# A change to a kernel

A Trainium2 kernel in raw Bass. Each change is traced through the code before it is run; then its result is given, and at the end why.

## The inputs

From the reference program:

~~~python
D_MODEL = 1024
BATCH = 1
SEQ = 256
DEPTH = 2
DEC_BATCH = 8
DEC_SEQ = 8
PAST_LEN = 2048
PAGE_SIZE = 128
N_META = 16
MIX_WIDTH = D_MODEL
POOL_WIDTH = MIX_WIDTH // 2
CONV_WIDTH = MIX_WIDTH - POOL_WIDTH
POOL_WINDOWS = (2, 4, 8, 16)
N_POOL_GROUPS = len(POOL_WINDOWS)
POOL_GROUP = POOL_WIDTH // N_POOL_GROUPS
POOL_BUF = max(POOL_WINDOWS) - 1
CONV_KERNEL = 31
CONV_BUF = CONV_KERNEL - 1
IN_COLS = POOL_WIDTH + 2 * CONV_WIDTH
D_FF = ((8 * D_MODEL // 3 + 255) // 256) * 256
N_EXPERTS = 8
TOP_K = 2
EXPERT_FF = 7 * D_MODEL // 2
N_DENSE = (DEPTH + 1) // 2
N_MOE = DEPTH // 2
RMS_EPS = 1e-6
LN_EPS = 1e-5
kernel_name = 'hybrid_pool_conformer_conv_decoder_step'
_drawn_inputs = setup_inputs
def setup_inputs(seed: int = 0) -> dict:
    key = jax.random.key(seed)
    ks = jax.random.split(key, 24)
    f32 = jnp.float32
    def nrm(k, shape, scale):
        return jax.random.normal(k, shape, f32) * scale
    return {
        'x_prompt': nrm(ks[0], (BATCH, SEQ, D_MODEL), 1.0),
        'x_sample': nrm(ks[1], (DEC_BATCH, DEC_SEQ, D_MODEL), 1.0),
        'state_pool': nrm(ks[2], (DEPTH, DEC_BATCH, POOL_BUF, POOL_WIDTH), 1.0),
        'state_conv': nrm(ks[3], (DEPTH, DEC_BATCH, CONV_BUF, CONV_WIDTH), 0.5),
        'meta_tokens': nrm(ks[4], (N_META, D_MODEL), 1.0),
        'norm1_g': 1.0 + nrm(ks[5], (DEPTH, D_MODEL), 0.02),
        'w_in': nrm(ks[6], (DEPTH, D_MODEL, IN_COLS), D_MODEL ** -0.5),
        'pool_w': nrm(ks[7], (DEPTH, N_POOL_GROUPS, POOL_GROUP, POOL_GROUP), POOL_GROUP ** -0.5),
        'pool_scale': 1.0 + nrm(ks[8], (DEPTH, POOL_WIDTH), 0.02),
        'conv_dw_w': nrm(ks[9], (DEPTH, CONV_KERNEL, CONV_WIDTH), CONV_KERNEL ** -0.5),
        'conv_dw_b': nrm(ks[10], (DEPTH, CONV_WIDTH), 0.02),
        'conv_ln_g': 1.0 + nrm(ks[11], (DEPTH, CONV_WIDTH), 0.02),
        'conv_ln_b': nrm(ks[12], (DEPTH, CONV_WIDTH), 0.02),
        'conv_pw_w': nrm(ks[13], (DEPTH, CONV_WIDTH, CONV_WIDTH), CONV_WIDTH ** -0.5),
        'w_out': nrm(ks[14], (DEPTH, MIX_WIDTH, D_MODEL), MIX_WIDTH ** -0.5),
        'norm2_g': 1.0 + nrm(ks[15], (DEPTH, D_MODEL), 0.02),
        'ffn_w_gate': nrm(ks[16], (N_DENSE, D_MODEL, D_FF), D_MODEL ** -0.5),
        'ffn_w_up': nrm(ks[17], (N_DENSE, D_MODEL, D_FF), D_MODEL ** -0.5),
        'ffn_w_down': nrm(ks[18], (N_DENSE, D_FF, D_MODEL), D_FF ** -0.5),
        'router_w': nrm(ks[19], (N_MOE, D_MODEL, N_EXPERTS), D_MODEL ** -0.5),
        'moe_w_gate': nrm(ks[20], (N_MOE, N_EXPERTS, D_MODEL, EXPERT_FF), D_MODEL ** -0.5),
        'moe_w_up': nrm(ks[21], (N_MOE, N_EXPERTS, D_MODEL, EXPERT_FF), D_MODEL ** -0.5),
        'moe_w_down': nrm(ks[22], (N_MOE, N_EXPERTS, EXPERT_FF, D_MODEL), EXPERT_FF ** -0.5),
        'final_norm_g': 1.0 + nrm(ks[23], (D_MODEL,), 0.02),
    }
def setup_inputs(seed=0):
    import zlib
    import numpy as np
    out = dict(_drawn_inputs(seed))
    spreads = {}
    factors = {}
    for name, (base, spread) in spreads.items():
        noise = np.random.default_rng([zlib.crc32(name.encode()), seed]).standard_normal(out[name].shape)
        drawn = base * np.exp(spread * noise) if base else spread * noise
        out[name] = jnp.asarray(drawn.astype(out[name].dtype))
    for name, factor in factors.items():
        out[name] = (out[name] * factor).astype(out[name].dtype)
    return out
~~~

## The kernel

This version passes the check below. Parts that the changes do not touch are left out, as marked.

~~~python
from contextlib import ExitStack
import concourse.bass as bass
from concourse import mybir
F32 = mybir.dt.float32
F32R = mybir.dt.float32r
I32 = mybir.dt.int32
U32 = mybir.dt.uint32
ALU = mybir.AluOpType
ACT = mybir.ActivationFunctionType
ds = bass.ds
P = 128
MM_BANKS = 6
# ... lines 13 to 16 left out
def hybrid_trunk(nc, x_prompt, x_sample, state_pool, state_conv, meta_tokens, norm1_g, w_in, pool_w,
# ... lines 18 to 20 left out
    D = x_prompt.shape[2]
    SEQ, META = x_prompt.shape[1], meta_tokens.shape[0]
    DB, DS = x_sample.shape[0], x_sample.shape[1]
# ... lines 24 to 30 left out
    EF = moe_w_gate.shape[3]
    KD = D // P
    TP = META + SEQ
    T = TP + DB * DS
    TT = T // 3
# ... lines 36 to 40 left out
    PSEG, CSEG = PB + TP, CB + TP
    PS1, CS1 = PB + DS, CB + DS
    PEXT, CEXT = PSEG + DB * PS1, CSEG + DB * CS1
# ... lines 44 to 61 left out
    NJ = EF // 512
    ES = 6 * NJ
    assert ES % RAW == 0
    NSEL = NE + 6
    def gate_slot(j):
        return 0 if j == 0 else 6 * j - 2
    def up_slot(j):
        return gate_slot(j) + 2
    def down_slot(j):
        return 6 * j + 8 if j < NJ - 1 else 6 * j + 4
# ... lines 72 to 93 left out
    with ExitStack() as ctx:
        def sem(name):
            return ctx.enter_context(nc.semaphore(name))
        def sb(name, shape, dt=F32, at=ctx):
            return at.enter_context(nc.sbuf_tensor(name, shape, dt))
# ... lines 99 to 102 left out
        ident = sb("ident", [P, P])
        ones = sb("ones", [P, P])
        before = sb("before", [P, P])
# ... lines 106 to 121 left out
        tap_hi = sb("tap_hi", [P, L * KC * TAPS], F32R, dense)
        tap_lo = sb("tap_lo", [P, L * KC * TAPS], F32, dense)
        x_hi = sb("x_hi", [P, KD, T], F32R, dense)
        x_lo = sb("x_lo", [P, KD, T], F32R, dense)
        rstd = sb("rstd", [P, T], F32, dense)
        scratch = sb("scratch", [P, 4, T], F32, dense)
        nrm_a, nrm_t = scratch[:, 0, :], scratch[:, 1, :]
        sqs, sq = scratch[:, 2, :], scratch[:, 3, :]
        mixer = ExitStack()
        m_hi = sb("m_hi", [P, KD, T], F32R, mixer)
        m_lo = sb("m_lo", [P, KD, T], F32R, mixer)
        pool_ext = sb("pool_ext", [P, NG, PEXT], F32, mixer)
        win_sum = sb("win_sum", [P, 2, PEXT], F32, mixer)
        conv_ext = sb("conv_ext", [P, KC, CEXT], F32, mixer)
        y = sb("y", [P, KC, T], F32, mixer)
        z = sb("z", [P, 4, T], F32, mixer)
        y_pool = sb("y_pool", [P, NG, T], F32, mixer)
        mixer.close()
        spread_in = scratch[0:TT, 0, :]
        e_hi = m_hi[:, KC:, :].rearrange("p k t -> p (k t)")[:, 0:3 * CSEG].rearrange("p (c t) -> p c t", c=3)
        e_lo = m_lo[:, KC:, :].rearrange("p k t -> p (k t)")[:, 0:3 * CSEG].rearrange("p (c t) -> p c t", c=3)
        ffn = ExitStack()
        f_hi = sb("f_hi", [P, NFT, T], F32R, ffn)
        f_lo = sb("f_lo", [P, NFT, T], F32R, ffn)
        gs, us = scratch[:, 0:2, :], scratch[:, 2:4, :]
        ffn.close()
        first = ExitStack()
        x_tok = sb("x_tok", [TT, 3, D], F32, first)
        par_rows = sb("par_rows", [64, P], F32, first)
        dw_rows = sb("dw_rows", [TAPS, L, CW], F32, first)
        first.close()
        dense.close()
# ... lines 154 to 160 stand in the diff
        xg_lo = sb("xg_lo", [P, KD, P], F32R, moe)
        act_s = sb("act_s", [P, 512], F32, moe)
        act_f = sb("act_f", [P, 512], F32, moe)
        ft_hi = sb("ft_hi", [P, 4, P], F32R, moe)
        ft_lo = sb("ft_lo", [P, 4, P], F32R, moe)
        o_hi = sb("o_hi", [P, D], F32R, moe)
        o_lo = sb("o_lo", [P, D], F32R, moe)
        sel = sb("sel", [TT, 3, P], F32R, moe)
        sel_t = sb("sel_t", [P, T], F32R, moe)
        slot_gate = sb("slot_gate", [P, 1], F32, moe)
        lg = sb("lg", [TT, 3, NE], F32, moe)
        top = sb("top", [TT, 3, 8], F32, moe)
        top_i = sb("top_i", [TT, 3, 8], U32, moe)
        top_f = sb("top_f", [TT, 3, 2], F32, moe)
        gt = sb("gt", [TT, 3, 4], F32, moe)
        hot1 = sb("hot1", [TT, 3, NE], F32, moe)
        hot2 = sb("hot2", [TT, 3, NE], F32, moe)
        hot = sb("hot", [TT, 3, NE], F32, moe)
        gates = sb("gates", [TT, 3, 2, NE], F32, moe)
        posm = sb("posm", [TT, 3, NE], F32, moe)
        posc = sb("posc", [TT, 3, 2, NE], F32, moe)
        POS = sb("POS", [TT, 3, NSEL], F32, moe)
        GT = sb("GT", [TT, 3, NSEL], F32, moe)
        cnt = sb("cnt", [P, NE], F32, moe)
        over = sb("over", [P, 2, NE], F32, moe)
        n_chunks = sb("n_chunks", [P, NE], F32, moe)
        key = sb("key", [P, 2, NE], F32, moe)
        pick = sb("pick", [P, 6, 2 * NE], F32, moe)
        prod = sb("prod", [P, 6, 2 * NE], F32, moe)
        key_sum = sb("key_sum", [P, 1], F32, moe)
        prod3 = sb("prod3", [TT, 3, 2 * NE], F32, moe)
        eids_f = sb("eids_f", [P, 8], F32, moe)
        table_load = sb("table_load", [1, 1], F32, moe)
        eids = sb("eids", [P, 8], I32, moe)
        ps = ctx.enter_context(nc.psum_tensor("ps", [P, 8, 512], F32))
        SUM_BANK, TOKEN_SUMS = ps[:, 6, 0:T], ps[0:TT, 7, 0:3]
        G_, U_, T_, X0, X1, X2 = (ps[:, i, :] for i in (0, 1, 2, 5, 6, 7))
        D_ = ps[:, 3:5, :]
        landed = [sem(f"landed{i}") for i in range(RAW)]
        hi_done, lo_done, w_used = sem("hi_done"), sem("lo_done"), sem("w_used")
        mm_done, evac = sem("mm_done"), sem("evac")
        consts = sem("consts")
        x_landed, par_landed, past_landed = sem("x_landed"), sem("par_landed"), sem("past_landed")
        x_hi_done, x_lo_done = sem("x_hi_done"), sem("x_lo_done")
        sq_ready, sums_done, sums_read = sem("sq_ready"), sem("sums_done"), sem("sums_read")
        ext_zero = sem("ext_zero")
        z_scaled, tanh_done, v_done = sem("z_scaled"), sem("tanh_done"), sem("v_done")
        pooled, pooled_hi, pooled_lo = sem("pooled"), sem("pooled_hi"), sem("pooled_lo")
        m_hi_done = sem("m_hi_done")
        e_hi_done, e_lo_done, y_ready = sem("e_hi_done"), sem("e_lo_done"), sem("y_ready")
        pool_lo_done = sem("pool_lo_done")
        tap_hi_done, tap_lo_done = sem("tap_hi_done"), sem("tap_lo_done")
        diag_hi_done, diag_lo_done, factors_done = sem("diag_hi_done"), sem("diag_lo_done"), sem("factors_done")
        ln_centred, ln_sq = sem("ln_centred"), sem("ln_sq")
        ln_scaled, ln_act, ln_lo = sem("ln_scaled"), sem("ln_act"), sem("ln_lo")
        sq_pair, sq_sum = sem("sq_pair"), sem("sq_sum")
        packed = sem("packed")
        rw_landed, conv_step = sem("rw_landed"), sem("conv_step")
        gate_scaled, silu_done = sem("gate_scaled"), sem("silu_done")
        f_ready, f_hi_done, f_lo_done = sem("f_ready"), sem("f_hi_done"), sem("f_lo_done")
        state_stored = sem("state_stored")
        gb_landed, hn_sq = sem("gb_landed"), sem("hn_sq")
        rwg_done, logits_done, hot_done, ranks_done = sem("rwg_done"), sem("logits_done"), sem("hot_done"), sem("ranks_done")
        gap_done, exp_done, hn_done, hn_hi_done, hn_lo_done = (sem(n) for n in ("gap_done", "exp_done", "hn_done", "hn_hi_done", "hn_lo_done"))
        tok_rstd = sem("tok_rstd")
        routed, extra_done = sem("routed"), sem("extra_done")
        top_done, route_step = sem("top_done"), sem("route_step")
        sel_ready, gather_done, xg_hi_done, xg_lo_done = (sem(n) for n in ("sel_ready", "gather_done", "xg_hi_done", "xg_lo_done"))
# ... lines 229 to 234 stand in the diff
        def h_group(i, k):
            return GROUP[[("x", k), ("wout", 0, k), ("down", k)][i]] + 1
        def token_pieces():
            out = []
            for name, start, n in (("meta", 0, META), ("prompt", META, SEQ), ("sample", TP, DB * DS)):
                at = start
                while at < start + n:
                    m = min(start + n, (at // TT + 1) * TT) - at
                    out.append((at // TT, at % TT, m, name, at - start))
                    at += m
            return out
        PIECES = token_pieces()
        SRC = {"meta": meta_tokens, "prompt": x_prompt[0], "sample": x_sample.rearrange("a b d -> (a b) d")}
        DST = {"prompt": y_prompt[0], "sample": y_sample.rearrange("a b d -> (a b) d")}
        def samples(ap):
            return ap.rearrange("p (b t) -> p b t", b=DB)
        def state_dsts(l):
            return [(pool_s[l].rearrange("b r d -> (b r) d"), DB * PB),
                    (conv_s[l, 0:HB].rearrange("b r d -> (b r) d"), DB * PB),
                    (conv_s[l, HB:DB].rearrange("b r d -> (b r) d"), DB * PB),
                    (pool_p[l, 0], PB), (conv_p[l, 0], CB)]
        SUMS = {name: i for i, name in enumerate(
            [("norm", 0), ("spread norm", 0), ("mean", 0), ("var", 0), ("spread var", 0), ("norm", 1),
             ("norm", 2), ("spread norm", 2), ("mean", 1), ("var", 1), ("spread var", 1)])}
        def raw_slot(i):
            return raw[:, i % RAW, :]
        def blk(w, k0, nk, c0, nc_):
            return w[k0 * P:(k0 + nk) * P, c0:c0 + nc_].rearrange("(k p) n -> p k n", p=P), nk, nc_
        def dense_slots():
            out = []
            for l in range(L):
                out += [blk(w_in[l], 0, KD, 256 * s, 256) for s in WIN_ORDER[:5]]
# ... lines 267 to 271 left out
                if l == 0:
# ... lines 273 to 275 left out
                    for c, parts in enumerate(DOWN_PARTS):
# ... lines 277 to 326 left out
        for j in range(NJ):
            PASS_USED[gate_slot(j) + 1] = (g_done, NJ, j + 1)
            PASS_USED[up_slot(j) + 1] = (u_done, NJ, j + 1)
        PASS_USED[down_slot(NJ - 1) + 1] = (d_done, 1, 2)
# ... lines 331 to 344 left out
        def split_hi_dense(act, n):
            r, hi, lo = parts(n, slot_size(n))
            if is_diag(n):
# ... lines 348 to 354 left out
                for j in range(taps):
                    at = (l * KC + c) * TAPS + a + j
                    nc.scalar.activation(lo[:, j * P:(j + 1) * P], ident[:], ACT.Copy, scale=tap_lo[:, at:at + 1]
# ... lines 358 to 362 left out
            nc.scalar.activation(hi, r, ACT.Copy).then_inc(hi_done, 1)
# ... lines 364 to 373 left out
        def split_hi_pass(act, p, i):
# ... lines 375 to 378 left out
            nc.scalar.activation(hi, r, ACT.Copy).then_inc(hi_done, 1)
# ... lines 380 to 385 left out
        def _(sp):
# ... lines 387 to 390 left out
            for n, (src, nk, ncol) in enumerate(SLOTS):
# ... lines 392 to 396 left out
                sp.dma_start(dst, src).then_inc(landed[n % RAW], 16)
            def load_expert(p, e):
                for j in range(NJ):
                    todo = [(gate_slot(j) + i, moe_w_gate, i, j) for i in (0, 1)]
                    todo += [(up_slot(j) + i, moe_w_up, i, j) for i in (0, 1)]
                    for jj in ([j - 1] if j else []) + ([j] if j == NJ - 1 else []):
                        todo += [(down_slot(jj) + i, moe_w_down, i, jj) for i in (0, 1)]
                    for i, w, half, jj in todo:
# ... lines 405 to 407 left out
                        if w is moe_w_down:
                            src = we[:, (4 * jj + 2 * half) * P:(4 * jj + 2 * half + 2) * P, :]
                            src = src.rearrange("a (k p) n -> p (a k) n", p=P)
                            dst = raw_slot(n).rearrange("p (k n) -> p k n", k=2)
                        else:
                            src = we[:, 4 * half * P:4 * (half + 1) * P, 512 * jj:512 * (jj + 1)]
                            src = src.rearrange("a (k p) n -> p (a k) n", p=P)
                            dst = raw_slot(n).rearrange("p (k n) -> p k n", k=4)
                        sp.dma_start(dst, src).then_inc(landed[n % RAW], 16)
# ... lines 417 to 434 left out
        def _(pool):
# ... lines 436 to 440 left out
            link(nc.gpsimd.memset(ident[:], 0.0))
            link(nc.gpsimd.affine_select(out=ident[:], in_=ident[:], compare_op=ALU.not_equal, fill=1.0,
# ... lines 443 to 465 left out
            def diagonals(l, k):
# ... lines 467 to 472 left out
                nc.gpsimd.tensor_tensor(
                    w_hi[:, n % SPLIT, 0:taps * P].rearrange("p (k n) -> p k n", k=taps),
                    ident[:].unsqueeze(1).broadcast_to([P, taps, P]),
                    tap_hi[:, at:at + taps].bitcast(F32).unsqueeze(2).broadcast_to([P, taps, P]), ALU.mult
                ).then_inc(diag_hi_done, 1)
            def mixer_layer(l):
# ... lines 479 to 494 left out
                for g in POOL_ORDER:
# ... lines 496 to 501 left out
                    src, shift = pool_ext[:, g, :], 1
                    for s in range(g + 1):
                        dst = win_sum[:, s % 2, :]
                        lo = 2 * shift - 1
                        link(nc.gpsimd.tensor_tensor(dst[:, lo:PEXT], src[:, lo:PEXT],
                                                     src[:, lo - shift:PEXT - shift], ALU.add))
                        src, shift = dst, 2 * shift
                    mean, win = win_sum[:, (g + 1) % 2, :], WINDOWS[g]
                    link(nc.gpsimd.tensor_scalar(mean[:, PB:PEXT], src[:, PB:PEXT], 1.0 / win, 0.0,
                                                 ALU.mult, ALU.add))
                    link(nc.gpsimd.tensor_tensor(mean[:, PB:PB + win - 1], src[:, PB:PB + win - 1],
# ... lines 513 to 528 left out
                else:
                    pool.wait_ge(mm_done, GROUP[("pool", 1, POOL_ORDER[-1])] + 1)
                    for i, g in enumerate((norm2_g[1:2, :], final_norm_g.rearrange("(a d) -> a d", a=1))):
                        pool.dma_start(gb[:, i, :], g.broadcast_to([TT, D])
# ... lines 533 to 535 left out
                    for t in range(3):
                        pool.wait_ge(hn_sq, 6)
                        nc.gpsimd.tensor_tensor(hn[:, t, :], yt[:, t, :], gb[:, 0, :], ALU.mult).then_inc(hn_done, 1)
                for i, (dst, rows) in enumerate(state_dsts(l)):
# ... lines 540 to 550 left out
            pool.wait_ge(routed, 1)
# ... lines 552 to 573 left out
            for i in range(6):
                for src, dst in ((posc, POS), (gates, GT)):
                    for t in range(3):
                        link(nc.gpsimd.tensor_tensor(prod3[:, t, :], src[:, t].rearrange("p c e -> p (c e)"),
# ... lines 578 to 593 left out
        def split_hi_gu(act, i, s):
# ... lines 595 to 597 left out
            nc.scalar.activation(hi, r, ACT.Copy).then_inc(hi_done, 1)
# ... lines 599 to 603 left out
        def _(act):
# ... lines 605 to 612 left out
            def x_hi_parts(i, l, which, ks=range(KD)):
                for k in ks:
# ... lines 615 to 617 left out
                    nc.scalar.activation(x_hi[:, k, :], h[:, k, :], ACT.Copy, scale=col(l, which, k)
                                         ).then_inc(x_hi_done, 1)
            def mixer_layer(l):
                b = MIX_BASE[l]
                if l == 0:
                    x_hi_parts(0, 0, NG1)
                    nc.scalar.activation(tap_hi[:], params[:, 64:], ACT.Copy).then_inc(tap_hi_done, 1)
                split_to(b + 2)
                for half in (0, 1):
                    split_to(b + (S_DIAG if half else 3))
                    for i in (0, 1):
                        c = 2 * half + i
# ... lines 630 to 633 left out
                    for q, c in enumerate(PE_TILES):
                        if c // 2 == half:
                            act.wait_ge(v_done, 8 * l + 2 * c + 1)
                            nc.scalar.activation(e_hi[:, q, :], conv_ext[:, c, 0:CSEG], ACT.Copy
                                                 ).then_inc(e_hi_done, 1)
                def pooled_high(g):
                    q = POOL_ORDER.index(g)
                    act.wait_ge(pooled, NG * l + q + 1)
                    nc.scalar.activation(pooled_at(g)[0], y_pool[:, g, :], ACT.Copy).then_inc(pooled_hi, 1)
                def m_high(name, k, scale):
                    act.wait_ge(mm_done, GROUP[name] + 1)
                    nc.scalar.activation(m_hi[:, k, :], ps[:, GROUP[name] % MM_BANKS, 0:T], ACT.Copy, scale=scale
# ... lines 646 to 654 left out
                for c in range(KC):
# ... lines 656 to 662 left out
                    nc.scalar.activation(x_hi[:, c, :], z[:, c, :], ACT.Copy).then_inc(ln_act, 1)
# ... lines 664 to 679 left out
            def gate_up(i, uu, split):
# ... lines 681 to 686 left out
                for x in (0, 1):
                    act.wait_ge(f_ready, u * 2 + (x + 1))
                    nc.scalar.activation(f_hi[:, ds(u * 2 + x, 1), :], us[:, x:x + 1, :], ACT.Copy
                                         ).then_inc(f_hi_done, 1)
            with act.Fori(0, LOOPS) as i:
                for uu in range(3):
                    gate_up(i, uu, lambda s, i=i: split_hi_gu(act, i, s))
            split_at[0] = FFN_BASE + 6 * LOOPS + 2
            for uu in range(FU - 3 * LOOPS):
                gate_up(LOOPS, uu, lambda s: split_to(FFN_BASE + 6 * LOOPS + s))
            n = DOWN_BASE
            for c, ks in enumerate(DOWN_PARTS):
                for _ in ks:
                    split_to(n + 2)
                    n += 1
                x_hi_parts(2, 1, NG1, (2 * c, 2 * c + 1))
            mixer_layer(1)
            def token_squares(tiles, ready, done):
                for t, i in tiles:
                    ready(t, i)
                    q = 3 * i + t
                    nc.scalar.activation(hn[:, q // 2, 512 * (q % 2):512 * (q % 2 + 1)], yt[:, t, 512 * i:512 * (i + 1)],
                                         ACT.Square, accum_out=nt[0:TT, t, 2 + i:3 + i]).then_inc(done, 1)
            token_squares([(t, i) for i in (0, 1) for t in range(3)],
                          lambda t, i: act.wait_ge(evac, GROUP[("htok", t, i)] + 1), hn_sq)
            act.wait_ge(evac, GROUP[("state", 1, 0)])
            for i, (_, rows) in enumerate(state_dsts(1)):
                q = GROUP[("state", 1, i)]
                act.wait_ge(mm_done, q + 1)
                nc.scalar.activation(state_io[0:rows, i, :], ps[0:rows, q % MM_BANKS, :], ACT.Copy).then_inc(evac, 1)
            act.wait_ge(tok_rstd, 1)
            for t in range(3):
                act.wait_ge(hn_done, t + 1)
                nc.scalar.activation(hn_hi[:, t, :], hn[:, t, :], ACT.Copy, scale=nt[0:TT, t, 1:2]).then_inc(hn_hi_done, 1)
# ... lines 721 to 730 stand in the diff
                act.wait_ge(comb_read, p * 6 + 1)
                for i in (0, 1):
                    nc.scalar.activation(o_hi[:, 512 * i:512 * (i + 1)], D_[:, i, :], ACT.Copy, scale=slot_gate[:, 0:1]
                                         ).then_inc(o_hi_done, 1)
            def expert_pass(p):
                def after(i):
                    for j in range(NJ):
                        c = p * NJ + j
                        if i == gate_slot(j) + 1:
                            act.wait_ge(g_done, c + 1)
                            act.wait_ge(e_f, c + 1)
                            nc.scalar.activation(act_s[:], G_, ACT.Silu).then_inc(e_silu, 1)
                        if i == (up_slot(0) + 1 if j == 0 else down_slot(j - 1) + 1):
                            act.wait_ge(t_done, c + 2)
                            nc.scalar.activation(ft_hi[:], T_.rearrange("p (k s) -> p k s", k=4), ACT.Copy
# ... lines 746 to 751 stand in the diff
                    if i == 0:
# ... lines 753 to 758 stand in the diff
            n_over = act.value_load(eids[0:1, 6:7], min_val=0, max_val=5)
            with act.If(n_over > 0):
                with act.Fori(0, n_over) as i:
                    expert_pass(i + NE)
                act.nop()
            n_pass = n_over + NE
            out_hi(n_pass)
            token_squares([(t, i) for t in range(3) for i in (0, 1)],
                          lambda t, i: act.wait_ge(comb_read, n_pass * 6 + (2 * t + i + 2)), fin_sq)
        @block.vector
        def _(dve):
            split_to, split_at = splitter(dve, split_lo_dense)
            step = [0]
            def link(ins):
                step[0] += 1
                ins.then_inc(dve_step, 1)
                dve.wait_ge(dve_step, step[0])
            def bank(name):
                return ps[:, GROUP[name] % MM_BANKS, :]
            def made(name):
                dve.wait_ge(mm_done, GROUP[name] + 1)
            def rsqrt(a, yy, tt):
                link(nc.vector.tensor_scalar(yy.bitcast(I32), a.bitcast(I32), 1, None, ALU.logical_shift_right))
                link(nc.vector.tensor_scalar(yy.bitcast(I32), yy.bitcast(I32), -1.0, RSQRT_SEED, ALU.mult, ALU.add))
                for _ in range(3):
                    link(nc.vector.tensor_tensor(tt, yy, yy, ALU.mult))
                    link(nc.vector.scalar_tensor_tensor(tt, tt, -0.5, a, ALU.mult, ALU.mult))
                    link(nc.vector.scalar_tensor_tensor(yy, tt, 1.5, yy, ALU.add, ALU.mult))
            def rstd_from_sum(name, n, eps):
                dve.wait_ge(sums_done, SUMS[name] + 1)
                link(nc.vector.tensor_scalar(nrm_a, SUM_BANK, 1.0 / n, eps, ALU.mult, ALU.add))
                dve.sem_inc(sums_read, 1)
                rsqrt(nrm_a, rstd[:], nrm_t)
            def rstd_by_token(name, n, eps):
# ... lines 793 to 796 left out
                nc.vector.tensor_tensor(spread_in.rearrange("p (t n) -> p t n", t=3),
                                        ident[0:TT, 0:TT].unsqueeze(1).broadcast_to([TT, 3, TT]),
# ... lines 799 to 814 left out
            def mixer_layer(l):
                b = MIX_BASE[l]
                def conv(chains, taps):
                    for j in taps:
                        for c, pr in chains:
                            if pr:
                                src, dst = conv_ext[:, c, j:j + TP], y[:, c, 0:TP]
                            else:
                                src = samples(conv_ext[:, c, CSEG:CEXT])[:, :, j:j + DS]
                                dst = samples(y[:, c, TP:T])
                            if j == (PE_TAPS[-1] if pr and c == PE_TILES[-1] else 0):
                                ins = nc.vector.tensor_scalar(dst, src, tap(l, c, j), col(l, DWB, c), ALU.mult, ALU.add)
                            else:
                                dve.wait_ge(conv_step, conv_n[0] - len(chains) + 1)
                                ins = nc.vector.scalar_tensor_tensor(dst, src, tap(l, c, j), dst, ALU.mult, ALU.add)
# ... lines 830 to 844 left out
                rstd_by_token(("norm", 2 * l), D, 1e-6)
# ... lines 846 to 849 left out
                for half in (0, 1):
                    s0 = 2 * half
                    split_to(b + s0 + 2)
                    if half:
# ... lines 854 to 860 left out
                    if half:
# ... lines 862 to 868 left out
                    if half == 0:
# ... lines 870 to 881 left out
                    for i in (0, 1):
                        c = 2 * half + i
# ... lines 884 to 889 left out
                    dve.wait_ge(v_done, 8 * l + 4 * (half + 1))
                    dve.wait_ge(evac, GROUP[("past_conv", l, 1)] + 1)
                    for q, c in enumerate(PE_TILES):
                        if c // 2 == half:
# ... lines 894 to 926 left out
                def m_low(name, k, scale=None):
                    dve.wait_ge(m_hi_done, KD * l + M_ORDER.index(k) + 1)
                    src, hi = bank(name)[:, 0:T], m_hi[:, k, :].bitcast(F32)
                    ins = (nc.vector.tensor_tensor(m_lo[:, k, :], src, hi, ALU.subtract) if scale is None else
                           nc.vector.scalar_tensor_tensor(m_lo[:, k, :], src, scale, hi, ALU.mult, ALU.subtract))
# ... lines 932 to 991 left out
                if l == 0:
                    for i, (_, rows) in enumerate(state_dsts(0)):
# ... lines 994 to 998 left out
            rstd_from_sum(("norm", 1), D, 1e-6)
# ... lines 1000 to 1027 left out
            for c, ks in enumerate(DOWN_PARTS):
# ... lines 1029 to 1040 left out
            def rstd_tokens():
                link(nc.vector.tensor_tensor(nt[0:TT, :, 3], nt[0:TT, :, 3], nt[0:TT, :, 2], ALU.add))
                link(nc.vector.tensor_scalar(nt[0:TT, :, 0], nt[0:TT, :, 3], 1.0 / D, 1e-6, ALU.mult, ALU.add))
# ... lines 1044 to 1070 left out
            def hn_low(t):
                dve.wait_ge(hn_hi_done, t + 1)
                nc.vector.scalar_tensor_tensor(hn_lo[:, t, :], hn[:, t, :], nt[0:TT, t, 1:2], hn_hi[:, t, :].bitcast(F32),
                                               ALU.mult, ALU.subtract).then_inc(hn_lo_done, 1)
            hn_low(0)
            hn_low(1)
            dve.wait_ge(ranks_done, 1)
            link(nc.vector.scalar_tensor_tensor(posm[:].rearrange("p t e -> p (t e)"), ps[0:TT, 7, 0:3 * NE], 1.0,
                                                hot[:].rearrange("p t e -> p (t e)"), ALU.add, ALU.mult))
            link(nc.vector.tensor_scalar(posm[:], posm[:], -1.0, None, ALU.add))
            link(nc.vector.tensor_copy(POS[:, :, 0:NE], posm[:]))
            def select(p):
                for t in range(3):
                    nc.vector.tensor_scalar(sel[:, t, :], iota_slot[0:TT, :], POS[:, t, ds(p, 1)], None, ALU.is_equal
                                            ).then_inc(sel_ready, 1)
            select(0)
            hn_low(2)
            dve.wait_ge(evac, N_GROUPS)
            nc.vector.memset(sel_t[:].bitcast(F32), 0.0).then_inc(route_step, 1)
            nc.vector.memset(slot_gate[:], 0.0).then_inc(route_step, 1)
            nc.vector.memset(D_, 0.0).then_inc(route_step, 1)
            dve.wait_ge(exp_done, 1)
            link(nc.vector.tensor_scalar(gt[:, :, 2], gt[:, :, 1], 1.0, None, ALU.add))
            link(nc.vector.reciprocal(gt[:, :, 2], gt[:, :, 2]))
            link(nc.vector.tensor_tensor(gt[:, :, 3], gt[:, :, 1], gt[:, :, 2], ALU.mult))
            link(nc.vector.tensor_tensor(gates[:, :, 0, :], hot1[:], over_experts(gt[:, :, 2]), ALU.mult))
            link(nc.vector.tensor_tensor(gates[:, :, 1, :], hot2[:], over_experts(gt[:, :, 3]), ALU.mult))
            link(nc.vector.tensor_tensor(gates[:, :, 0, :], gates[:, :, 0, :], gates[:, :, 1, :], ALU.add))
            nc.vector.tensor_copy(gates[:, :, 1, :], gates[:, :, 0, :]).then_inc(route_step, 1)
            nc.vector.tensor_copy(GT[:, :, 0:NE], gates[:, :, 0, :]).then_inc(route_step, 1)
            nc.vector.tensor_copy(cnt[:], ps[:, 7, 3 * NE:4 * NE]).then_inc(route_step, 1)
            dve.wait_ge(route_step, 6)
            dve.sem_inc(routed, 1)
            dve.sem_inc(selt_read, 2)
            dve.sem_inc(d_done, 1)
# ... lines 1106 to 1112 stand in the diff
            def out_lo(p):
                for i in (0, 1):
                    dve.wait_ge(o_hi_done, p * 2 + (i + 1))
                    cols = slice(512 * i, 512 * (i + 1))
                    nc.vector.scalar_tensor_tensor(o_lo[:, cols], D_[:, i, :], slot_gate[:, 0:1],
                                                   o_hi[:, cols].bitcast(F32), ALU.mult, ALU.subtract).then_inc(o_lo_done, 1)
            def add_outputs(p, parts_):
                for i in parts_:
                    t, half = divmod(i, 2)
                    dve.wait_ge(comb_done, p * 6 + (i + 1))
                    cols = yt[:, t, 512 * half:512 * (half + 1)]
                    nc.vector.tensor_tensor(cols, cols, (X0, X1, X2)[i % 3][0:TT, :], ALU.add).then_inc(comb_read, 1)
            def hidden(c):
                dve.wait_ge(u_done, c + 1)
                dve.wait_ge(e_silu, c + 2)
                dve.wait_ge(t_done, c + 1)
                nc.vector.tensor_tensor(act_f[:], act_s[:], U_, ALU.mult).then_inc(e_f, 1)
            def expert_pass(p):
                def after(i):
                    for j in range(NJ):
                        c = p * NJ + j
                        if i == up_slot(j) + 1 and j:
                            hidden(c)
                        if i == (up_slot(0) + 1 if j == 0 else down_slot(j - 1) + 1):
                            dve.wait_ge(ft_hi_done, c + 1)
                            nc.vector.tensor_tensor(ft_lo[:], T_.rearrange("p (k s) -> p k s", k=4),
                                                    ft_hi[:].bitcast(F32), ALU.subtract).then_inc(ft_lo_done, 1)
                    if i == 0:
                        out_lo(p)
                    for q in range(3):
                        if i == up_slot(0) + 1 + q:
                            add_outputs(p, [q])
                        if i == down_slot(0) + 1 + q:
                            add_outputs(p, [3 + q])
                    if i == gate_slot(4) + 1:
                        dve.wait_ge(selt_done, p + 1)
                        nc.vector.tensor_copy(sel_t[:], X0[:, 0:T]).then_inc(selt_read, 1)
                        nc.vector.tensor_copy(slot_gate[:], X1[:, 0:1]).then_inc(selt_read, 1)
                    if i == gate_slot(4) + 1:
                        dve.wait_ge(extra_done, 1)
                        select(p + 1)
                for i in range(ES):
                    if i == up_slot(0) + 3:
                        hidden(p * NJ)
# ... lines 1157 to 1177 left out
        def _(pe):
# ... lines 1179 to 1193 left out
            def sums(name, rhs, ready, count):
# ... lines 1195 to 1197 left out
                for c, x in enumerate(rhs):
# ... lines 1199 to 1215 left out
            for k in range(KD):
                out = group(("x", k))
                for t in range(3):
                    ins = nc.tensor.transpose(out[:, TT * t:TT * (t + 1)], x_tok[:, t, P * k:P * (k + 1)], ident[0:TT, 0:TT])
# ... lines 1220 to 1222 left out
            nc.tensor.transpose(out[:, 0:64], par_rows[:], ident[0:64, 0:64])
            for l in range(L):
                for c in range(KC):
                    o = 64 + (l * KC + c) * TAPS
                    ins = nc.tensor.transpose(out[:, o:o + TAPS], dw_rows[:, l, P * c:P * (c + 1)], ident[0:TAPS, 0:TAPS])
# ... lines 1228 to 1241 left out
            def mixer_layer(l):
# ... lines 1243 to 1256 left out
                for g in range(NG):
                    ins = nc.tensor.transpose(out[:, n_rows * g:n_rows * (g + 1)], state_io[:, 0, P * g:P * (g + 1)],
                                              ident[0:n_rows, 0:n_rows])
                ins.then_inc(mm_done, 1)
                for i in (0, 1):
                    out = group(("past_conv", l, i))
                    for c in (0, 1):
                        for hb in (0, 1):
                            at = n_rows * (2 * c + hb)
                            ins = nc.tensor.transpose(out[:, at:at + n_rows],
                                                      state_io[:, 1 + hb, P * (2 * i + c):P * (2 * i + c + 1)],
                                                      ident[0:n_rows, 0:n_rows])
# ... lines 1269 to 1275 left out
                for q, c in enumerate(PE_TILES):
                    out = group(("conv", l, c))
                    pe.wait_ge(e_lo_done, len(PE_TILES) * l + q + 1)
                    for k, (first, end) in enumerate(DIAG_PARTS[q]):
# ... lines 1280 to 1322 left out
                for s in range(4):
# ... lines 1324 to 1338 left out
                    if l == 1 and m in HALF_DONE:
# ... lines 1340 to 1342 left out
                        for t in range(3):
                            out = group(("htok", t, i))
                            for k in range(4):
                                ins = nc.tensor.transpose(out[0:TT, P * k:P * (k + 1)],
                                                          h[:, 4 * i + k, TT * t:TT * (t + 1)], ident[:])
# ... lines 1348 to 1357 left out
                for i, (_, rows) in enumerate(state_dsts(l)):
                    out = group(("state", l, i))
                    for g in range(NG):
                        ins = nc.tensor.transpose(out[0:rows, P * g:P * (g + 1)], srcs[i](g), ident[:])
# ... lines 1362 to 1375 left out
                                      k == 0, k == KD - 1)
                        ins.then_inc(mm_done, 1)
            with pe.Fori(0, LOOPS) as i:
                for uu in range(3):
                    gate_up(i, uu)
            for uu in range(FU - 3 * LOOPS):
                gate_up(LOOPS, uu)
            n = DOWN_BASE
            for c, ks in enumerate(DOWN_PARTS):
                outs = [group(("down", 2 * c + i)) for i in (0, 1)]
                k0 = 0
                for part, nk in enumerate(ks):
                    split_ready(n)
                    hi, lo = dense_slot(n, 256)
                    pe.wait_ge(f_lo_done, min(k0 + nk, NFT))
                    for i in (0, 1):
                        for k in range(nk):
                            cols = slice(P * i, P * (i + 1))
                            ins = mm3(outs[i][:, 0:T], hi[:, k, cols], lo[:, k, cols], f_hi[:, k0 + k, :], f_lo[:, k0 + k, :],
                                      k0 + k == 0, k0 + k == NFT - 1)
                        if part == len(ks) - 1:
                            ins.then_inc(mm_done, 1)
                    if part < len(ks) - 1:
                        ins.then_inc(w_used, 1)
                    k0 += nk
                    n += 1
            mixer_layer(1)
            pe.wait_ge(hot_done, 1)
            for t in range(3):
                for u in range(t + 1):
                    nc.tensor.matmul(ps[0:TT, 7, NE * t:NE * (t + 1)], (before if u == t else ones)[0:TT, 0:TT],
                                     hot[:, u, :], start=(u == 0), stop=(u == t))
# ... lines 1408 to 1422 stand in the diff
                for i in outputs:
                    t, half = divmod(i, 2)
                    pe.wait_ge(comb_read, p * 6 + max(i - 1, 1))
                    for o in (o_hi, o_lo):
                        ins = nc.tensor.matmul((X0, X1, X2)[i % 3][0:TT, :], sel_t[:, TT * t:TT * (t + 1)],
                                               o[:, 512 * half:512 * (half + 1)], start=(o is o_hi), stop=(o is o_lo))
                    ins.then_inc(comb_done, 1)
            def expert_pass(p):
                def hidden(j, slot0, out, done):
                    for half in (0, 1):
                        i = slot0 + half
                        pe.wait_ge(lo_done, p * ES + (MOE_BASE + i + 1))
                        _, hi, lo = (x.rearrange("p (k n) -> p k n", k=4) for x in parts(MOE_BASE + i))
                        for k in range(4):
                            kk = 4 * half + k
                            ins = mm3(out, xg_hi[:, kk, :], xg_lo[:, kk, :], hi[:, k, :], lo[:, k, :], kk == 0, kk == 7)
                        ins.then_inc(done if half else w_used, 1)
                def down(j):
                    pe.wait_ge(ft_lo_done, p * NJ + (j + 2))
                    if j == 0:
                        pe.wait_ge(o_lo_done, p * 2 + 2)
                    for half in (0, 1):
                        i = down_slot(j) + half
                        pe.wait_ge(lo_done, p * ES + (MOE_BASE + i + 1))
                        _, hi, lo = (x.rearrange("p (k n) -> p k n", k=2) for x in parts(MOE_BASE + i))
                        for k in range(2):
                            for d in (0, 1):
                                cols = slice(512 * d, 512 * (d + 1))
                                kk = 2 * half + k
                                ins = mm3(D_[:, d, :], ft_hi[:, kk, :], ft_lo[:, kk, :], hi[:, k, cols], lo[:, k, cols],
                                          j == 0 and kk == 0, j == NJ - 1 and kk == 3)
                        ins.then_inc(d_done if j == NJ - 1 and half else w_used, 1)
                pe.wait_ge(xg_lo_done, p * 2 + 2)
                for j in range(NJ):
                    c = p * NJ + j
                    pe.wait_ge(e_silu, c + 1)
                    hidden(j, gate_slot(j), G_, g_done)
                    pe.wait_ge(e_f, c + 1)
                    hidden(j, up_slot(j), U_, u_done)
                    if j:
                        down(j - 1)
                    if j < 2:
                        combine(p, range(3 * j, 3 * j + 3))
                    pe.wait_ge(e_f, c + 2)
                    pe.wait_ge(ft_lo_done, c + 1)
                    for k in range(4):
                        ins = nc.tensor.transpose(T_[:, P * k:P * (k + 1)], act_f[:, P * k:P * (k + 1)], ident[:])
                    ins.then_inc(t_done, 1)
                    if j == 3:
                        pe.wait_ge(comb_read, p * 6 + 7)
                        for t in range(3):
                            nc.tensor.transpose(X0[:, TT * t:TT * (t + 1)], sel[:, t, :].bitcast(F32), ident[0:TT, 0:TT])
                        for t in range(3):
# ... lines 1476 to 1488 stand in the diff
            n_over = pe.value_load(eids[0:1, 6:7], min_val=0, max_val=5)
            with pe.If(n_over > 0):
                with pe.Fori(0, n_over) as i:
                    expert_pass(i + NE)
                pe.nop()
            combine(n_over + NE, range(6))
_INS = ['x_prompt', 'x_sample', 'state_pool', 'state_conv', 'meta_tokens', 'norm1_g', 'w_in', 'pool_w', 'pool_scale',
        'conv_dw_w', 'conv_dw_b', 'conv_ln_g', 'conv_ln_b', 'conv_pw_w', 'w_out', 'norm2_g', 'ffn_w_gate', 'ffn_w_up',
        'ffn_w_down', 'router_w', 'moe_w_gate', 'moe_w_up', 'moe_w_down', 'final_norm_g']
def kernel(**inputs):
    import numpy as _np
    import concourse.bacc as _bacc
    from concourse import mybir as _mybir
    from concourse.bass_utils import run_bass_kernel_spmd as _run
    nc = _bacc.Bacc("TRN2", target_bir_lowering=False, num_devices=1)
    arrays, args = {}, []
    for name in _INS:
        a = _np.ascontiguousarray(inputs[name])
        arrays[f"in_{name}_dram"] = a
        args.append(nc.dram_tensor(f"in_{name}_dram", a.shape, _mybir.dt.from_np(a.dtype), kind="ExternalInput").ap())
    layers, prompts = inputs["w_in"].shape[0], inputs["x_prompt"].shape[0]
    pool_state, conv_state = inputs["state_pool"].shape, inputs["state_conv"].shape
    outs = [inputs["x_prompt"].shape, inputs["x_sample"].shape,
            (layers, prompts) + tuple(pool_state[2:]), (layers, prompts) + tuple(conv_state[2:]),
            pool_state, conv_state]
    for i, shape in enumerate(outs):
        args.append(nc.dram_tensor(f"out_{i}_dram", tuple(shape), _mybir.dt.float32, kind="ExternalOutput").ap())
    hybrid_trunk(nc, *args)
    r = _run(nc, [arrays], core_ids=[0])
    return tuple(r.results[0][f"out_{i}_dram"] for i in range(len(outs)))
~~~

## The check

Each version is built for the chip and then run in the instruction-level simulator with its race detector on. The run must end, and the outputs must be finite and agree with the reference within bounds. A version can fail by a data race, a semaphore race, a deadlock, NaN or inf, wrong values, a read of memory that it has not written, or a refusal by the build. The simulator fills memory that was never written with NaN and refuses most reads of bytes that still belong to an earlier tile.

## Change 1, to the kernel above

~~~diff
--- before.py
+++ after.py
@@ -154,7 +154,8 @@
         moe = ctx
         gb = sb("gb", [TT, 2, D], F32, moe)
         yt = sb("yt", [TT, 3, D], F32, moe)
-        hn = sb("hn", [TT, 3, D], F32, moe)
+        hn_all = sb("hn", [P, 3, D], F32, moe)
+        hn, xs = hn_all[0:TT], hn_all[:, 0, :]
         hn_hi = sb("hn_hi", [TT, 3, D], F32R, moe)
         hn_lo = sb("hn_lo", [TT, 3, D], F32R, moe)
         xg_hi = sb("xg_hi", [P, KD, P], F32R, moe)
@@ -229,6 +230,7 @@
         g_done, u_done, e_silu, e_f, t_done, ft_hi_done, ft_lo_done, d_done = (
             sem(n) for n in ("g_done", "u_done", "e_silu", "e_f", "t_done", "ft_hi_done", "ft_lo_done", "d_done"))
         o_hi_done, o_lo_done, comb_done, comb_read = (sem(n) for n in ("o_hi_done", "o_lo_done", "comb_done", "comb_read"))
+        xs_done, x_turned = sem("xs_done"), sem("x_turned")
         selt_done, selt_read = sem("selt_done"), sem("selt_read")
         fin_sq, fin_out, stored = sem("fin_sq"), sem("fin_out"), sem("stored")
         dve_step, act_step, pool_step = sem("dve_step"), sem("act_step"), sem("pool_step")
@@ -721,10 +723,14 @@
             act.wait_ge(gap_done, 1)
             nc.scalar.activation(gt[:, :, 1], gt[:, :, 0], ACT.Exp).then_inc(exp_done, 1)
             def gathered_hi(p):
+                act.wait_ge(x_turned, p * 2 + 2)
+                for i, x in enumerate((X2, X0)):
+                    nc.scalar.activation(xg_hi[:, 4 * i:4 * i + 4, :], x.rearrange("p (k s) -> p k s", k=4), ACT.Copy
+                                         ).then_inc(xg_hi_done, 1)
+            def rows_copy(p):
                 act.wait_ge(gather_done, p * 2 + 2)
                 for i, x in enumerate((X0, X1)):
-                    nc.scalar.activation(xg_hi[:, 4 * i:4 * i + 4, :], x.rearrange("p (k s) -> p k s", k=4), ACT.Copy
-                                         ).then_inc(xg_hi_done, 1)
+                    nc.scalar.activation(xs[:, 512 * i:512 * (i + 1)], x, ACT.Copy).then_inc(xs_done, 1)
             def out_hi(p):
                 act.wait_ge(d_done, p + 1)
                 act.wait_ge(selt_read, p * 2 + 2)
@@ -746,6 +752,8 @@
                                                  ).then_inc(ft_hi_done, 1)
                     if i == 0:
                         out_hi(p)
+                    if i == gate_slot(NJ - 1):
+                        rows_copy(p + 1)
                 nc.scalar.activation(table_load[:], ones[0:1, 0:1], ACT.Silu)
                 for i in range(ES):
                     split_hi_pass(act, p, i)
@@ -753,6 +761,7 @@
                         gathered_hi(p)
                     else:
                         after(i - 2)
+            rows_copy(0)
             with act.Fori(0, NE) as p:
                 expert_pass(p)
             act.wait_ge(extra_done, 1)
@@ -1106,7 +1115,7 @@
             for s in (e_silu, e_f, t_done, ft_lo_done, comb_read):
                 dve.sem_inc(s, 1)
             def gathered_lo(p):
-                for i, x in enumerate((X0, X1)):
+                for i, x in enumerate((X2, X0)):
                     dve.wait_ge(xg_hi_done, p * 2 + (i + 1))
                     nc.vector.tensor_tensor(xg_lo[:, 4 * i:4 * i + 4, :], x.rearrange("p (k s) -> p k s", k=4),
                                             xg_hi[:, 4 * i:4 * i + 4, :].bitcast(F32), ALU.subtract).then_inc(xg_lo_done, 1)
@@ -1408,15 +1417,21 @@
             for u in range(3):
                 ins = nc.tensor.matmul(ps[:, 7, 3 * NE:4 * NE], ones[0:TT, :], hot[:, u, :], start=(u == 0), stop=(u == 2))
             ins.then_inc(ranks_done, 1)
-            def gather(p, half):
+            def gather(p):
                 pe.wait_ge(sel_ready, p * 3 + 3)
-                for m in range(4 * half, 4 * half + 4):
+                for half, out in enumerate((X0, X1)):
                     for t in range(3):
                         for src in (hn_hi, hn_lo):
-                            ins = nc.tensor.matmul((X0, X1)[half][:, P * (m % 4):P * (m % 4 + 1)],
-                                                   src[:, t, P * m:P * (m + 1)], sel[:, t, :],
+                            ins = nc.tensor.matmul(out, sel[:, t, :], src[:, t, 512 * half:512 * (half + 1)],
                                                    start=(t == 0 and src is hn_hi), stop=(t == 2 and src is hn_lo))
-                ins.then_inc(gather_done, 1)
+                    ins.then_inc(gather_done, 1)
+            def turn_rows(p):
+                pe.wait_ge(xs_done, p * 2 + 2)
+                for half, out in enumerate((X2, X0)):
+                    for k in range(4):
+                        m = 4 * half + k
+                        ins = nc.tensor.transpose(out[:, P * k:P * (k + 1)], xs[:, P * m:P * (m + 1)], ident[:])
+                    ins.then_inc(x_turned, 1)
             def combine(p, outputs):
                 pe.wait_ge(o_lo_done, p * 2 + 2)
                 pe.wait_ge(selt_read, p * 2 + 2)
@@ -1476,13 +1491,14 @@
                             ins = nc.tensor.matmul(X1[:, 0:1], sel[:, t, :].bitcast(F32), GT[:, t, ds(p, 1)],
                                                    start=(t == 0), stop=(t == 2))
                         ins.then_inc(selt_done, 1)
-                    if j >= NJ - 2:
+                    if j == NJ - 2:
                         pe.wait_ge(selt_read, p * 2 + 4)
-                        gather(p + 1, j - (NJ - 2))
+                        gather(p + 1)
+                turn_rows(p + 1)
                 down(NJ - 1)
             pe.wait_ge(hn_lo_done, 3)
-            gather(0, 0)
-            gather(0, 1)
+            gather(0)
+            turn_rows(0)
             with pe.Fori(0, NE) as p:
                 expert_pass(p)
             pe.wait_ge(extra_done, 1)
~~~

### Trace

Step 1. Hunks in order.
- SBUF: `hn` grows from TT=112 to 128 partitions at the same bytes per partition. `hn` becomes a view, and `xs` is the `hn` tile 0 over all 128 partitions.
- Semaphores: `xs_done` and `x_turned` are new.
- ACT: `gathered_hi` reads X2, X0 after `x_turned`. New `rows_copy` reads X0, X1 and writes `xs`.
- ACT pass: `rows_copy(p + 1)` in `after(gate_slot(NJ - 1))`, and `rows_copy(0)` before the loop.
- DVE: `gathered_lo` reads X2, X0.
- PE: `gather(p)` has `sel` stationary and 512 columns moving, into X0 and X1. `turn_rows` transposes `xs` into X2 and X0.
- PE schedule: the whole gather goes at j == NJ-2, `turn_rows(p + 1)` before `down(NJ - 1)`, and both for pass 0 before the loop.

Sizes: T = 16+256+64 = 336, TT = 112, EF = 3584, NJ = 7, ES = 42. X0, X1, X2 are banks 5, 6, 7.

Step 2. Operands and mathematics. `sel[:, t, :]` is [112,128] and `src` is [112,512], both F32R, so the output is [128,512], exactly one 2 KiB bank. Start flag on t=0 with `hn_hi`, stop on t=2 with `hn_lo`: one group per bank. The transpose takes F32 `xs` [128,128] with the full `ident` and gives [feature, slot] at column P*k, which is the layout `rearrange("p (k s) -> p k s", k=4)` expects. X2 carries m=0..3 and X0 m=4..7, in the same order in `gathered_hi` and `gathered_lo`. The values are the same sums as before.

Step 3. Is `xs` filled before it is read, on partitions 112..127 too? `rows_copy` writes all 128 partitions and 1024 columns, and the matmul output covers 128 partitions. `turn_rows` waits `xs_done >= p*2+2`, which counts both halves. Nothing unwritten is read.

Step 4. Does `rows_copy(0)` overwrite `hn` tile 0 too early? It waits `gather_done >= 2`. PE gathers only after `pe.wait_ge(hn_lo_done, 3)`, and each `hn_low(t)` waits `hn_hi_done`, so the ACT and DVE reads of `hn` are finished. The final `token_squares` writes `hn` again after `comb_read >= n_pass*6+2`. That value needs matmuls of the last `combine`, issued after `turn_rows(n_pass)`, and MATMULs complete in program order on PE. Both ends of `xs` are covered.

Step 5. Middle pass, deadlock. ACT reaches `after(34)` at i=36, since gate_slot(6)=34. There it waits `gather_done >= (p+1)*2+2`. PE issues that at j=5, after gate slots 28,29, up 30,31 and down(4) slots 32,33, all of which ACT has split by i=36. The j=5 `e_silu` comes at after(29), and the ft copy for j=5 at after(down_slot(4)+1)=after(33), both earlier. `gather(p+1)` needs `selt_read >= p*2+4` and `sel_ready >= (p+1)*3+3`, and DVE supplies both at gate_slot(4)+1=23. PE then does j=6 and waits `xs_done`, which ACT posts without needing j=6. No cycle shows in these lines; the ring waits of `split_hi_pass` are left out.

Step 6. Banks in a middle pass. Gather into X0, X1: their last readers are the `sel_t` and `slot_gate` copies, covered by `selt_read >= p*2+4`. `turn_rows(p+1)` into X2: the last X2 reader is `add_outputs` i=5, and PE waited `comb_read >= p*6+7` at j=3. The seed of 1 plus 6(p+1) makes exactly that number. `turn_rows` into X0: the ACT reads are covered by `xs_done`. `combine(p+1)` into X0 and X2 follows `pe.wait_ge(xg_lo_done, p * 2 + 2)` for that pass, and X1's reads ended with `xs_done`. `xg_hi` is rewritten after `x_turned`, which follows the last `hidden` on PE. In the last pass the same counts hold with p=NE-1 or the final overflow pass.

Step 7. First pass, bank 7. What did bank 7 hold before X2's first write? PE put the ranks in `ps[0:TT, 7, 0:24]` and the counts in `ps[:, 7, 3*NE:4*NE]`, columns 24..31. DVE reads them twice. The `posm` read is linked ahead of `select(0)`, so `sel_ready >= 3` covers it. The second is
`nc.vector.tensor_copy(cnt[:], ps[:, 7, 3 * NE:4 * NE]).then_inc(route_step, 1)`,
and it comes after `select(0)`, `hn_low(2)`, the memsets, `dve.wait_ge(exp_done, 1)` and the gate operations.

Step 8. Does anything hold `turn_rows(0)` until that read is finished? PE's waits before the first transpose into X2 are `hn_lo_done >= 3`, posted by `hn_low(2)` ahead of the copy; `sel_ready >= 3`, posted by `select(0)` ahead of it; and `xs_done >= 2`. The last comes from ACT, whose preceding waits are `gap_done`, ahead of `exp_done` and hence of the copy, and `gather_done >= 2`, which PE posts itself. None descends from the `cnt` copy. The signals that do, among them `routed`, the two seeded `selt_read` and the seeded `d_done`, are all posted after `route_step >= 6`, and neither PE nor ACT waits on them before `turn_rows(0)`. Before the change X2's first writer was `combine(0, ...)`, behind `pe.wait_ge(selt_read, p * 2 + 2)`, which those seeds release. The early gather used only X0 and X1. The new write lands ahead of that wait.

Step 9. Consequence. The k=0 transpose writes bank 7 columns 0..127 on 128 partitions, the same bytes as columns 24..31. PE and DVE are unordered on them. The Trainium skill's PSUM page says a TensorE write and a VectorE read of one bank and quadrant at once is a collision, and that PSUM must be guarded by semaphore per bank and quadrant. If the transposes came first, `cnt` would hold token features and the overflow routing would be wrong; if the copy came first, values would be right, yet the pair would remain unordered. The gather's 12 wide matmuls plus two ACT copies run beside the DVE memsets of 336 and 1024 columns and about seven small operations, so the timings are near each other and nothing fixes the order.

Step 10. Remaining. The other early seeds (`e_silu`, `e_f`, `t_done`, `ft_lo_done`, `comb_read`) come after `routed`, with unchanged users. Two added semaphores are modest; the total is not fully printed. No SBUF bytes per partition are added.

Step 11. Steady-state passes hold together; the fault is at the start, between `turn_rows(0)` into X2 and the `cnt` copy from bank 7. It comes before any loop pass and lacks a happens-before edge on every schedule. Wrong values would be only a possible consequence. The forecast is a data race on PSUM bank 7.

Verdict before the run: it fails with a data race (chance of passing: 6 in 100).

### Result

The version failed with a data race.

~~~text
PsumBankConflict: PSUM bank conflict (core 0): PE WRITE(ps) and the earlier DVE READ(ps) both use PSUM bank 7, partitions 0-31, and nothing orders them: the earlier instruction is DVE instruction #765 and engine PE is only synchronized with DVE instructions through #753.
Prior Instruction I-4399 : DVE TensorCopy out=[dt.float32@cnt_set:[[8, 128], [1, 8]]] in=[dt.float32@ps_set+3608:[[4096, 128], [1, 8]]]  update:S[route_step]++1
Current Instruction I-8298 :  PE Matmult wait:S[xs_done]>=2 out=[dt.float32@ps_set+3584:[[4096, 128], [1, 128]]] in=[dt.float32@ident_set:[[128, 128], [1, 128]], dt.float32@hn_set:[[3072, 128], [1, 128]]] start_tensor_calc=True stop_tensor_calc=True is_transpose=True tile_size=(128, 128) tile_position=(0, 0) 
~~~

## Trying a fix

Steps 7 and 8 found it. Earlier DVE #765 is the `cnt` copy, offset 3608 being bank 7 column 24; PE, synchronized only through #753, transposes at 3584 after `xs_done`. `turn_rows(0)` needs an edge from that copy; the existing `selt_read` seed follows `route_step >= 6`.

~~~diff
--- before.py
+++ after.py
@@ -1499,4 +1499,5 @@
             pe.wait_ge(hn_lo_done, 3)
             gather(0)
+            pe.wait_ge(selt_read, 2)
             turn_rows(0)
             with pe.Fori(0, NE) as p:
~~~

The seed of two on `selt_read` is issued only after the `cnt` copy completes, so every transpose into X2 follows that read. DVE reaches the seed without needing `turn_rows(0)`, so no cycle appears, and the next increments need `selt_done` from a later PE instruction. No count or space changes. The remaining risk is a second fault in later passes or in left-out readers of `hn`; the printed waits cover the steady state. Chance of passing: 88 in 100.

The patched version passed the check.

The run confirms that waiting for the seed orders the start-up reads of bank 7 before `turn_rows(0)`; the patched version was not run on a chip. The patch cures the fault by adding a missing edge. It gives up some overlap: the seed also follows the memsets and the gate operations, so the first transposes wait for those too. The added wait does not hold the gather, which stands ahead of it. The printed code shows no second place to mend.

## Why change 1 failed

The Trainium skill's PSUM page gives the rule: accesses by two engines to one bank and quadrant need a semaphore between them. Before the change, X2 was first written by `combine`, behind `pe.wait_ge(selt_read, p * 2 + 2)`, and the early gather used X0 and X1 only. The page makes an overlap a hardware error with wrong data, so a chip is exposed whenever the two meet; a transpose that lands first corrupts `cnt`.

The trace in hindsight. The forecast was right. Steps 7 and 8 decided it, and both hold.

Step 5 rests partly on left-out lines, the ring waits of `split_hi_pass`, and says so. The closeness of timings in step 9 is an estimate, and the finding does not need it.

The pass of the patched version supports the steady-state conclusions of steps 5 and 6 in the simulator.

To carry over. When a change moves an early write to a PSUM bank that setup code also uses under another name, list every setup read or write of that bank by another engine, in the quadrants that the new write touches, and check that waits ahead of the first new write order it after each of them, since the loop's own waits may start too late.
